# Attention stage: order of the q, k and v projections within each dilation group, and the waits that follow from it

A Trainium2 kernel in raw Bass, reviewed for correctness before it was run.

## The reference

~~~python
import math
import jax, jax.numpy as jnp
from jax import lax
import numpy as np
D_MODEL = 1024
BATCH = 1
SEQ = 512
DEPTH = 2
N_MIXERS = 2
DILATED_GROUPS = ((128, 1), (512, 4), (2048, 16))
N_DIL_GROUPS = len(DILATED_GROUPS)
A_HEADS = 16
A_HEAD_DIM = D_MODEL // A_HEADS
ATTN_BLOCK = 128
ROPE_THETA = 10000.0
GDN_HEADS = 8
GDN_HEAD_DIM = D_MODEL // GDN_HEADS
GDN_WIDTH = GDN_HEADS * GDN_HEAD_DIM
CONV_WIDTH = 4
GDN_CHUNK = 64
N_EXPERTS = 64
TOP_K = 8
N_EXPERT_GROUPS = 8
TOPK_GROUPS = 4
EXPERT_DIM = 256
SHARED_DIM = 256
ROUTED_SCALE = 2.5
MOE_BLOCK = 128
ALPHA = (2 * DEPTH) ** 0.25
BETA = (8 * DEPTH) ** -0.25
LN_EPS = 1e-5
RMS_EPS = 1e-6
kernel_name = "hybrid_dilated_attn_gdn_moe_deepnorm"
def layer_norm(x, g, b):
    xf = x.astype(jnp.float32)
    mu = jnp.mean(xf, -1, keepdims=True)
    var = jnp.mean(jnp.square(xf - mu), -1, keepdims=True)
    return ((xf - mu) * lax.rsqrt(var + LN_EPS) * g + b).astype(x.dtype)
def modulate(x, c, w_ada, b_ada):
    shift, scale, gate = jnp.split(c @ w_ada + b_ada, 3, axis=-1)
    h = x * (1.0 + scale[:, None, :]) + shift[:, None, :]
    return h, 1.0 + gate[:, None, :]
def deepnorm_residual(x, y, gate, g, b):
    return layer_norm(ALPHA * x + gate * y, g, b)
def rotary(t, positions):
    half = t.shape[-1] // 2
    inv_freq = ROPE_THETA ** (-jnp.arange(half, dtype=jnp.float32) / half)
    ang = positions.astype(jnp.float32)[..., None] * inv_freq
    cos = jnp.cos(ang)[:, :, None, :]
    sin = jnp.sin(ang)[:, :, None, :]
    t1 = t[..., :half].astype(jnp.float32)
    t2 = t[..., half:].astype(jnp.float32)
    return jnp.concatenate([t1 * cos - t2 * sin, t2 * cos + t1 * sin], axis=-1)
def dilated_window_attention(q, k, v, window, dil):
    B, H, S, hd = q.shape
    steps = window // dil
    assert steps <= ATTN_BLOCK
    span = dil * ATTN_BLOCK
    Sp = -(-S // span) * span
    L = Sp // dil
    nb = L // ATTN_BLOCK
    pad = ((0, 0), (0, 0), (0, Sp - S), (0, 0))
    def by_residue(t):
        return jnp.pad(t, pad).reshape(B, H, L, dil, hd).transpose(0, 1, 3, 2, 4)
    def kv_blocks(t):
        t = jnp.pad(by_residue(t), ((0, 0), (0, 0), (0, 0), (ATTN_BLOCK, 0), (0, 0)))
        t = t.reshape(B, H, dil, nb + 1, ATTN_BLOCK, hd)
        return jnp.concatenate([t[:, :, :, :-1], t[:, :, :, 1:]], axis=-2)
    qb = by_residue(q).reshape(B, H, dil, nb, ATTN_BLOCK, hd)
    kb = kv_blocks(k)
    vb = kv_blocks(v)
    s = jnp.einsum('bhrnqd,bhrnkd->bhrnqk', qb, kb)
    qi = jnp.arange(ATTN_BLOCK)[:, None]
    kj = jnp.arange(2 * ATTN_BLOCK)[None, :]
    dist = qi + ATTN_BLOCK - kj
    band = (dist >= 0) & (dist <= steps)
    before_start = (jnp.arange(nb)[:, None, None] == 0) & (kj[None] < ATTN_BLOCK)
    valid = band[None] & ~before_start
    s = jnp.where(valid, s, -jnp.inf)
    m = jnp.max(s, axis=-1, keepdims=True)
    p = jnp.exp(s - m)
    l = jnp.sum(p, axis=-1, keepdims=True)
    o = jnp.einsum('bhrnqk,bhrnkd->bhrnqd', p, vb) / l
    lse = (m + jnp.log(l))[..., 0]
    o = o.reshape(B, H, dil, L, hd).transpose(0, 1, 3, 2, 4).reshape(B, H, Sp, hd)[:, :, :S]
    lse = lse.reshape(B, H, dil, L).transpose(0, 1, 3, 2).reshape(B, H, Sp)[:, :, :S]
    return o, lse
def dilated_attention_mixer(h, positions, w_in, w_out):
    B, S, D = h.shape
    proj = (h @ w_in).reshape(B, S, N_DIL_GROUPS, 3, A_HEADS, A_HEAD_DIM)
    scale = A_HEAD_DIM ** -0.5
    outs, lses = [], []
    for gi, (window, dil) in enumerate(DILATED_GROUPS):
        q = (rotary(proj[:, :, gi, 0], positions) * scale).transpose(0, 2, 1, 3)
        k = rotary(proj[:, :, gi, 1], positions).transpose(0, 2, 1, 3)
        v = proj[:, :, gi, 2].astype(jnp.float32).transpose(0, 2, 1, 3)
        o, lse = dilated_window_attention(q, k, v, window, dil)
        outs.append(o)
        lses.append(lse)
    wts = jax.nn.softmax(jnp.stack(lses), axis=0)
    o = jnp.sum(wts[..., None] * jnp.stack(outs), axis=0)
    o = o.transpose(0, 2, 1, 3).reshape(B, S, A_HEADS * A_HEAD_DIM).astype(h.dtype)
    return o @ w_out
def causal_depthwise_conv(x, w):
    K = w.shape[0]
    S = x.shape[1]
    xp = jnp.pad(x, ((0, 0), (K - 1, 0), (0, 0)))
    y = xp[:, 0:S] * w[0]
    for j in range(1, K):
        y = y + xp[:, j:j + S] * w[j]
    return y
def l2_normalize(t):
    return t * lax.rsqrt(jnp.sum(jnp.square(t), -1, keepdims=True) + RMS_EPS)
def gated_delta_rule(q, k, v, g, beta):
    B, S, H, dk = q.shape
    dv = v.shape[-1]
    C = GDN_CHUNK
    N = S // C
    def chunks(t):
        t = jnp.moveaxis(t.astype(jnp.float32), 2, 1)
        return t.reshape((B, H, N, C) + t.shape[3:])
    q, k, v, g, beta = chunks(q), chunks(k), chunks(v), chunks(g), chunks(beta)
    gc = jnp.cumsum(g, axis=-1)
    causal = jnp.tril(jnp.ones((C, C), bool))
    strict = jnp.tril(jnp.ones((C, C), bool), -1)
    decay = jnp.exp(jnp.where(causal, gc[..., :, None] - gc[..., None, :], -jnp.inf))
    kb = k * beta[..., None]
    lower = jnp.where(strict, jnp.einsum('bhnid,bhnjd->bhnij', kb, k) * decay, 0.0)
    a_mat = lower + jnp.eye(C, dtype=jnp.float32)
    rhs = jnp.concatenate([v * beta[..., None], kb * jnp.exp(gc)[..., None]], axis=-1)
    sol = lax.linalg.triangular_solve(a_mat, rhs, left_side=True, lower=True,
                                      unit_diagonal=True)
    u, w = sol[..., :dv], sol[..., dv:]
    qk = jnp.einsum('bhnid,bhnjd->bhnij', q, k) * decay
    qg = q * jnp.exp(gc)[..., None]
    kdec = k * jnp.exp(gc[..., -1:] - gc)[..., None]
    glast = jnp.exp(gc[..., -1])
    def step(state, xs):
        u_n, w_n, qk_n, qg_n, kdec_n, gl_n = xs
        v_new = u_n - jnp.einsum('bhcd,bhde->bhce', w_n, state)
        o = (jnp.einsum('bhcd,bhde->bhce', qg_n, state)
             + jnp.einsum('bhij,bhje->bhie', qk_n, v_new))
        state = state * gl_n[..., None, None] + jnp.einsum('bhcd,bhce->bhde', kdec_n, v_new)
        return state, o
    xs = tuple(jnp.moveaxis(t, 2, 0) for t in (u, w, qk, qg, kdec, glast))
    _, o = lax.scan(step, jnp.zeros((B, H, dk, dv), jnp.float32), xs)
    return o.transpose(1, 0, 3, 2, 4).reshape(B, S, H, dv)
def gated_deltanet_mixer(h, w_in, conv_w, a_log, dt_bias, norm_w, w_out):
    B, S, D = h.shape
    H, dh, W = GDN_HEADS, GDN_HEAD_DIM, GDN_WIDTH
    proj = h @ w_in
    qkv = jax.nn.silu(causal_depthwise_conv(proj[..., :3 * W], conv_w))
    z = proj[..., 3 * W:4 * W].astype(jnp.float32).reshape(B, S, H, dh)
    a = proj[..., 4 * W:4 * W + H].astype(jnp.float32)
    b = proj[..., 4 * W + H:].astype(jnp.float32)
    qkv = qkv.astype(jnp.float32).reshape(B, S, 3, H, dh)
    q = l2_normalize(qkv[:, :, 0]) * dh ** -0.5
    k = l2_normalize(qkv[:, :, 1])
    v = qkv[:, :, 2]
    beta = jax.nn.sigmoid(b)
    g = -jnp.exp(a_log.astype(jnp.float32)) * jax.nn.softplus(a + dt_bias)
    o = gated_delta_rule(q, k, v, g, beta)
    o = o * lax.rsqrt(jnp.mean(jnp.square(o), -1, keepdims=True) + RMS_EPS) * norm_w
    o = o * jax.nn.silu(z)
    return o.reshape(B, S, W).astype(h.dtype) @ w_out
def swiglu(x, w1, w3, w2):
    return (jax.nn.silu(x @ w1) * (x @ w3)) @ w2
def moe(h, router_w, router_bias, w1, w3, w2, ws1, ws3, ws2):
    B, S, D = h.shape
    T = B * S
    xt = h.reshape(T, D)
    scores = jax.nn.sigmoid((xt @ router_w).astype(jnp.float32))
    biased = scores + router_bias.astype(jnp.float32)
    grp = biased.reshape(T, N_EXPERT_GROUPS, N_EXPERTS // N_EXPERT_GROUPS)
    gscore = jnp.sum(lax.top_k(grp, 2)[0], axis=-1)
    _, gidx = lax.top_k(gscore, TOPK_GROUPS)
    gmask = jnp.any(gidx[..., :, None] == jnp.arange(N_EXPERT_GROUPS), axis=-2)
    emask = jnp.repeat(gmask, N_EXPERTS // N_EXPERT_GROUPS, axis=-1)
    _, eidx = lax.top_k(jnp.where(emask, biased, -jnp.inf), TOP_K)
    gates = jnp.take_along_axis(scores, eidx, axis=-1)
    gates = gates / jnp.sum(gates, -1, keepdims=True) * ROUTED_SCALE
    n_assign = T * TOP_K
    flat_e = eidx.reshape(-1)
    flat_tok = jnp.repeat(jnp.arange(T, dtype=jnp.int32), TOP_K)
    flat_w = gates.reshape(-1)
    order = jnp.argsort(flat_e)
    se, stok, sw = flat_e[order], flat_tok[order], flat_w[order]
    counts = jnp.bincount(flat_e, length=N_EXPERTS)
    start = jnp.cumsum(counts) - counts
    padded = (counts + MOE_BLOCK - 1) // MOE_BLOCK * MOE_BLOCK
    pend = jnp.cumsum(padded)
    pstart = pend - padded
    dest = pstart[se] + jnp.arange(n_assign) - start[se]
    n_blocks = -(-n_assign // MOE_BLOCK) + N_EXPERTS
    P = n_blocks * MOE_BLOCK
    row_tok = jnp.full((P,), T, jnp.int32).at[dest].set(stok)
    row_w = jnp.zeros((P,), jnp.float32).at[dest].set(sw)
    blk_e = jnp.minimum(jnp.searchsorted(pend, jnp.arange(n_blocks) * MOE_BLOCK, side='right'),
                        N_EXPERTS - 1)
    x_pad = jnp.concatenate([xt, jnp.zeros((1, D), xt.dtype)], axis=0)
    def expert_block(acc, blk):
        tok, wt, e = blk
        y = swiglu(x_pad[tok], w1[e], w3[e], w2[e])
        return acc.at[tok].add(y * wt[:, None].astype(y.dtype)), None
    acc, _ = lax.scan(expert_block, jnp.zeros((T + 1, D), xt.dtype),
                      (row_tok.reshape(n_blocks, MOE_BLOCK),
                       row_w.reshape(n_blocks, MOE_BLOCK), blk_e))
    out = acc[:T] + swiglu(xt, ws1, ws3, ws2)
    return out.reshape(B, S, D)
def setup_inputs(seed: int = 0) -> dict:
    key = jax.random.key(seed)
    ks = jax.random.split(key, 24)
    D = D_MODEL
    n_a = (DEPTH + 1) // 2
    n_b = DEPTH // 2
    H = GDN_HEADS
    def nrm(k, shape, s):
        return jax.random.normal(k, shape, jnp.float32) * s
    x = nrm(ks[0], (BATCH, SEQ, D), 1.0)
    c = nrm(ks[1], (BATCH, D), 1.0)
    positions = jnp.broadcast_to(jnp.arange(SEQ, dtype=jnp.int32), (BATCH, SEQ))
    ada_w = nrm(ks[2], (DEPTH, 2, D, 3 * D), 0.1 * D ** -0.5)
    ada_b = nrm(ks[3], (DEPTH, 2, 3 * D), 0.02)
    ln_g = 1.0 + nrm(ks[4], (DEPTH, 2, D), 0.02)
    ln_b = nrm(ks[5], (DEPTH, 2, D), 0.02)
    attn_w_in = nrm(ks[6], (n_a, D, N_DIL_GROUPS * 3 * A_HEADS * A_HEAD_DIM), D ** -0.5)
    attn_w_out = nrm(ks[7], (n_a, A_HEADS * A_HEAD_DIM, D), BETA * (A_HEADS * A_HEAD_DIM) ** -0.5)
    gdn_w_in = nrm(ks[8], (n_b, D, 4 * GDN_WIDTH + 2 * H), D ** -0.5)
    gdn_conv_w = nrm(ks[9], (n_b, CONV_WIDTH, 3 * GDN_WIDTH), CONV_WIDTH ** -0.5)
    gdn_a_log = jnp.log(jax.random.uniform(ks[10], (n_b, H), jnp.float32, 1.0, 16.0))
    dt = jnp.exp(jax.random.uniform(ks[11], (n_b, H), jnp.float32,
                                    math.log(1e-3), math.log(1e-1)))
    gdn_dt_bias = jnp.log(jnp.expm1(dt))
    gdn_norm_w = 1.0 + nrm(ks[12], (n_b, GDN_HEAD_DIM), 0.02)
    gdn_w_out = nrm(ks[13], (n_b, GDN_WIDTH, D), BETA * GDN_WIDTH ** -0.5)
    router_w = nrm(ks[14], (DEPTH, D, N_EXPERTS), D ** -0.5)
    router_bias = nrm(ks[15], (DEPTH, N_EXPERTS), 0.01)
    expert_w1 = nrm(ks[16], (DEPTH, N_EXPERTS, D, EXPERT_DIM), D ** -0.5)
    expert_w3 = nrm(ks[17], (DEPTH, N_EXPERTS, D, EXPERT_DIM), D ** -0.5)
    expert_w2 = nrm(ks[18], (DEPTH, N_EXPERTS, EXPERT_DIM, D), BETA * EXPERT_DIM ** -0.5)
    shared_w1 = nrm(ks[19], (DEPTH, D, SHARED_DIM), D ** -0.5)
    shared_w3 = nrm(ks[20], (DEPTH, D, SHARED_DIM), D ** -0.5)
    shared_w2 = nrm(ks[21], (DEPTH, SHARED_DIM, D), BETA * SHARED_DIM ** -0.5)
    return {"x": x, "c": c, "positions": positions, "ada_w": ada_w, "ada_b": ada_b,
            "ln_g": ln_g, "ln_b": ln_b, "attn_w_in": attn_w_in, "attn_w_out": attn_w_out,
            "gdn_w_in": gdn_w_in, "gdn_conv_w": gdn_conv_w, "gdn_a_log": gdn_a_log,
            "gdn_dt_bias": gdn_dt_bias, "gdn_norm_w": gdn_norm_w, "gdn_w_out": gdn_w_out,
            "router_w": router_w, "router_bias": router_bias, "expert_w1": expert_w1,
            "expert_w3": expert_w3, "expert_w2": expert_w2, "shared_w1": shared_w1,
            "shared_w3": shared_w3, "shared_w2": shared_w2}
def reference(x, c, positions, ada_w, ada_b, ln_g, ln_b, attn_w_in, attn_w_out,
              gdn_w_in, gdn_conv_w, gdn_a_log, gdn_dt_bias, gdn_norm_w, gdn_w_out,
              router_w, router_bias, expert_w1, expert_w3, expert_w2,
              shared_w1, shared_w3, shared_w2):
    for i in range(DEPTH):
        j = i // N_MIXERS
        h, gate = modulate(x, c, ada_w[i, 0], ada_b[i, 0])
        if i % N_MIXERS == 0:
            y = dilated_attention_mixer(h, positions, attn_w_in[j], attn_w_out[j])
        else:
            y = gated_deltanet_mixer(h, gdn_w_in[j], gdn_conv_w[j], gdn_a_log[j],
                                     gdn_dt_bias[j], gdn_norm_w[j], gdn_w_out[j])
        x = deepnorm_residual(x, y, gate, ln_g[i, 0], ln_b[i, 0])
        h, gate = modulate(x, c, ada_w[i, 1], ada_b[i, 1])
        y = moe(h, router_w[i], router_bias[i], expert_w1[i], expert_w3[i], expert_w2[i],
                shared_w1[i], shared_w3[i], shared_w2[i])
        x = deepnorm_residual(x, y, gate, ln_g[i, 1], ln_b[i, 1])
    return x
_drawn_inputs = setup_inputs
def setup_inputs(seed=0):
    import zlib
    import numpy as np
    out = dict(_drawn_inputs(seed))
    spreads = {}
    factors = {'gdn_norm_w': 3.587}
    for name, (base, spread) in spreads.items():
        noise = np.random.default_rng([zlib.crc32(name.encode()), seed]).standard_normal(out[name].shape)
        drawn = base * np.exp(spread * noise) if base else spread * noise
        out[name] = __import__('jax').numpy.asarray(drawn.astype(out[name].dtype))
    for name, factor in factors.items():
        out[name] = (out[name] * factor).astype(out[name].dtype)
    return out
~~~

## The kernel before

This version passed the check below.

Parts that the change does not touch are left out, as marked.

~~~python
from contextlib import ExitStack
import numpy as np
import concourse.bass as bass
from concourse import mybir
F32 = mybir.dt.float32
BF16 = mybir.dt.bfloat16
I32 = mybir.dt.int32
U32 = mybir.dt.uint32
ALU = mybir.AluOpType
ACT = mybir.ActivationFunctionType
AX = mybir.AxisListType
P = 128
SEQ, D = 512, 1024
TT = SEQ // P
KT = D // P
DEPTH = 2
ALPHA = (2 * DEPTH) ** 0.25
LN_EPS, RMS_EPS = 1e-5, 1e-6
NEG = -1e30
HEADS, HD = 16, 64
GROUPS = 3
WINDOW0 = 128
QUADS = HEADS // 4
QF = 4 * HD
RES = 4
ROPE_THETA = 10000.0
GH, GD = 8, 128
CONV = 4
NE, TOPK, NG, TOPG = 64, 8, 8, 4
ED = 256
CAP = P
OVB = SEQ * TOPK // (CAP + 1)
ROUTED_SCALE = 2.5
class Stage:
    def __init__(self, nc, tag):
        self.nc, self.tag, self.ctx, self.sems = nc, tag, ExitStack(), []
    def sb(self, name, shape, dt=F32):
        return self.ctx.enter_context(self.nc.sbuf_tensor(f"{self.tag}_{name}", shape, dt))
    def ps(self, name, shape, dt=F32):
        return self.ctx.enter_context(self.nc.psum_tensor(f"{self.tag}_{name}", shape, dt))
    def sem(self, name):
        s = self.ctx.enter_context(self.nc.semaphore(f"{self.tag}_{name}"))
# ... lines 43 to 70 left out
def alloc_core(nc, ctx):
    c = Core()
    def sb(name, shape, dt=F32):
        return ctx.enter_context(nc.sbuf_tensor(f"core_{name}", shape, dt))
# ... lines 75 to 105 left out
class AdaRows:
    TURNS = 4
    QA = 3 * D // TURNS
# ... lines 109 to 162 left out
def norm_stage(nc, c, A, norm, mod, ada_rows=None, h_rows=None, out=None, weights=None):
    direct = mod is not None and ada_rows is None
    st = Stage(nc, f"norm{norm}")
    SLOTS = 2
# ... lines 167 to 294 left out
                        dve.wait_ge(x_ready[t], 1)
            if mod is not None:
                dve.wait_ge(h_ready, TT)
        if norm is not None:
            @block.gpsimd
            def _(pool):
                pool.wait_ge(rows_in, 32)
                for n, t in enumerate(on_pool):
                    pool.wait_ge(xn_ready, t + 1)
                    if mod is not None:
                        pool.wait_ge(h_ready, t + 1)
                    pool.tensor_tensor(xn[:, t], xn[:, t], g[:], ALU.mult).then_inc(pool_step, 1)
                    pool.wait_ge(pool_step, n + 1)
                    pool.tensor_tensor(c.x[:, t], xn[:, t], b[:], ALU.add).then_inc(x_ready[t], 1)
                for t in on_pool:
                    pool.wait_ge(x_ready[t], 1)
        @block.tensor
        def _(pe):
            if direct:
                pe.wait_ge(spread, 1)
                for k in range(KT):
                    pe.wait_ge(w_in[k % SLOTS], 16 * (k // SLOTS + 1))
                    for n in range(6):
                        last = nc.tensor.matmul(ada_ps[n][:], cb[:, k], w[:, k % SLOTS, n * 512:(n + 1) * 512],
                                                start=k == 0, stop=k == KT - 1)
                    last.then_inc(w_used if k < KT - 1 else ada_sum, 1)
            if mod is not None:
                for t in range(TT):
                    pe.wait_ge(h_ready, t + 1)
                    for q in range(2):
                        if t:
                            pe.wait_ge(laid, 2 * t - 1 + q)
                        for k in range(4):
                            last = nc.tensor.transpose(tp[q][:, k], h[:, t, 4 * q + k::KT], c.ident[:])
                        last.then_inc(turned, 1)
    st.close()
def attention_stage(nc, c, A, ada_rows):
    st = Stage(nc, "attn")
    SLOTS = 3
    CH = 3 * GROUPS
    NPROJ = 2 * CH
    PC = 2 * SLOTS
    NROT = 4 * GROUPS
    UNITS = 4 * RES
    KEYS = SEQ + 2 * P
    C1, C2 = 6.28125, float(np.float32(0.0019350051879882812))
    C3 = float(2 * np.pi - C1 - C2)
    ROUND = 12582912.0
    w = st.sb("w", [P, SLOTS, KT, QF])
    v = st.sb("v", [P, GROUPS, TT, QF])
    q = st.sb("q", [P, GROUPS, 2, 2, SEQ])
    k = st.sb("k", [P, GROUPS, 2, SEQ])
    raw = st.sb("raw", [P, 2, SEQ])
    swp = st.sb("swp", [P, 2, SEQ])
    rot = st.sb("rot", [P, 2, SEQ])
    cos = st.sb("cos", [P, SEQ])
    sin = st.sb("sin", [P, SEQ])
    mask = st.sb("mask", [P, RES, KEYS])
    sm = st.sb("sm", [P, 2, KEYS])
    prob = st.sb("prob", [P, 2, KEYS])
    probT = st.sb("probT", [P, 2, KEYS])
    o = st.sb("o", [P, 2, P])
    oT = st.sb("oT", [P, KT, SEQ])
    small = st.sb("small", [P, 12])
    top = small[:, 0:2]
    bias = small[:, 2:4]
    den = small[:, 4:8]
    rden = small[:, 8:12]
    freq = st.sb("freq", [P, 2])
    halfpi = st.sb("halfpi", [P, 1])
    pos = st.sb("pos", [P, SEQ], I32)
    diff = st.sb("diff", [P, P], I32)
    ada = AdaRows(nc, c, st, A, (1, 2), ada_rows, 2)
    proj = [st.ps(f"proj{n}", [P, 512]) for n in range(2)]
    sc = st.ps("sc", [P, 1024])
    tp = st.ps("tp", [P, 8, P])
    pv = st.ps("pv", [P, 512])
    po = st.ps("po", [P, 512])
    sem = st.sem
    w_in = [sem(f"w_in{n}") for n in range(SLOTS)]
    proj_done, proj_free = sem("proj_done"), sem("proj_free")
    raw_ready, rot_done = sem("raw_ready"), sem("rot_done")
    swp_in = [sem(f"swp_in{n}") for n in range(2)]
    sc_done, sm_ready, bias_ready, p_ready = sem("sc_done"), sem("sm_ready"), sem("bias_ready"), sem("p_ready")
    tp_done, pT_ready, pv_done, o_ready = sem("tp_done"), sem("pT_ready"), sem("pv_done"), sem("o_ready")
    oT_done, oT_ready = sem("oT_done"), sem("oT_ready")
    dve_step, pool_step, tables_in, angle_ready = sem("dve_step"), sem("pool_step"), sem("tables_in"), sem("angle_ready")
    sin_ready, diff_ready, parity_ready, mask_ready = sem("sin_ready"), sem("diff_ready"), sem("parity_ready"), sem("mask_ready")
    turn_seen = sem("turn_seen")
    y_done, y_used = sem("y_done"), sem("y_used")
    DVE_T = NROT // 2 + 2 * NROT + UNITS
    half = HD // 2
    f = np.arange(P)
    table = np.stack([ROPE_THETA ** (-(f % half).astype(np.float32) / np.float32(half)),
                      np.where(f % HD < half, -1.0, 1.0)], 1).astype(np.float32)
    table_dram = nc.inline_tensor(table, "rope_table")
    w_dram = A["attn_w_in"][0].rearrange("(p k) (g s n) -> p k g s n", k=KT, g=GROUPS, s=3)
    wo_dram = A["attn_w_out"][0].rearrange("(k p) n -> p k n", p=P)
    side = [pv[:, P:P + ada.QA // 2], po[:, P:P + ada.QA // 2]]
    chunks = [(g, s) for g in range(GROUPS) for s in (2, 0, 1)]
    with nc.Block() as block:
        @block.sync
        def _(sp):
            sp.sem_inc(ada.stored, 16)
            with sp.Fori(0, QUADS) as i:
                ada.load_bias(sp, i)
                for n, (g, s) in enumerate(chunks):
                    sp.wait_ge(proj_done, NPROJ * i + 2 * n + 2)
                    sp.sem_inc(turn_seen, 1)
                    sp.dma_start(w[:, n % SLOTS], w_dram[:, :, g, s, bass.ds(i * QF, QF)]).then_inc(w_in[n % SLOTS], 16)
                ada.store(sp, i)
            for n in range(4):
                if n < SLOTS:
                    sp.wait_ge(proj_done, NPROJ * QUADS + 2 * n + 2)
                else:
                    sp.wait_ge(y_done, TT * (n - SLOTS + 1))
                sp.dma_start(w[:, n % SLOTS], wo_dram[:, :, n * QF:(n + 1) * QF]).then_inc(w_in[n % SLOTS], 16)
            sp.wait_ge(ada.stored, 16 * QUADS + 16)
        @block.scalar
        def _(act):
            act.sem_inc(proj_free, 2)
            act.sem_inc(pT_ready, 1)
            act.dma_start(pos[:], A["positions"][0].rearrange("(a n) -> a n", a=1).partition_broadcast(P)).then_inc(tables_in, 16)
            act.dma_start(freq[:], table_dram.ap()).then_inc(tables_in, 16)
            act.wait_ge(angle_ready, 2)
            nc.scalar.activation(sin[:], raw[:, 0], ACT.Sin).then_inc(sin_ready, 1)
            nc.scalar.activation(cos[:], raw[:, 1], ACT.Sin, scale=-1.0, bias=halfpi[:]).then_inc(sin_ready, 1)
            with act.Fori(0, QUADS) as i:
                n = m = 0
                for g, s in chunks:
                    for half_ in range(2):
                        act.wait_ge(proj_done, NPROJ * i + n + 1 + PC)
                        if s == 2:
                            nc.scalar.copy(v[:, g, 2 * half_:2 * half_ + 2, :],
                                           proj[n % 2][:].rearrange("p (t f) -> p t f", f=QF)).then_inc(proj_free, 1)
                        else:
                            act.wait_ge(rot_done, NROT * i + m + 1)
                            nc.scalar.copy(raw[:, m % 2], proj[n % 2][:]).then_inc(proj_free, 1)
                            act.wait_ge(proj_free, NPROJ * i + n + 3)
                            for d in range(4):
                                e = d ^ 1
                                act.dma_start(swp[32 * d:32 * d + 32, m % 2], raw[32 * e:32 * e + 32, m % 2])\
                                   .then_inc(swp_in[m % 2], 16)
                            m += 1
                        n += 1
                for step in range(UNITS + 1):
                    u = step - 1
                    if u >= 0:
                        act.wait_ge(tp_done, UNITS * i + u + 3)
                        act.wait_ge(pv_done, UNITS * i + u + 1)
                        nc.scalar.copy(probT[:, u % 2], tp[:, 0:6].rearrange("p b q -> p (b q)")).then_inc(pT_ready, 1)
                    u = step
                    if u < UNITS:
                        act.wait_ge(bias_ready, UNITS * i + u + 1)
                        act.wait_ge(tp_done, UNITS * i + u + 1)
                        nc.scalar.activation(prob[:, u % 2], sm[:, u % 2], ACT.Exp, bias=bias[:, u % 2:u % 2 + 1],
                                             scale=HD ** -0.5, accum_out=den[:, u % 4:u % 4 + 1]).then_inc(p_ready, 1)
        @block.gpsimd
        def _(pool):
            ch = Chain(pool, pool_step)
            ch.do(pool.iota(diff[:], pattern=[[-1, P]], base=P, channel_multiplier=1))
            ch.do(pool.memset(mask[:, :, 0:SEQ + P], 0.0))
            ch.sync()
            pool.sem_inc(diff_ready, 1)
            pool.wait_ge(parity_ready, 1)
            for t in range(2):
                m = mask[:, 0, SEQ + t * P:SEQ + (t + 1) * P]
                ch.do(pool.affine_select(out=m, in_=m, compare_op=ALU.is_ge, fill=NEG, base=0,
                                         pattern=[[-1, P]], channel_multiplier=1))
            ch.sync()
            for r in range(RES):
                m = mask[:, r, 0:SEQ]
                if r:
                    ch.do(pool.tensor_copy(mask[:, r, SEQ:KEYS], mask[:, 0, SEQ:KEYS]))
                ch.do(pool.affine_select(out=m, in_=m, compare_op=ALU.is_ge, fill=NEG, base=r,
                                         pattern=[[-1, SEQ]], channel_multiplier=RES))
                ch.sync()
                pool.affine_select(out=m, in_=m, compare_op=ALU.is_ge, fill=NEG, base=WINDOW0 - r,
                                   pattern=[[1, SEQ]], channel_multiplier=-RES).then_inc(mask_ready, 1)
            pool.wait_ge(mask_ready, RES)
            with pool.Fori(0, QUADS) as i:
                for j in range(ada.steps):
                    ada.load(pool, i, j)
        @block.vector
        def _(dve):
            dve.sem_inc(rot_done, 2)
            dve.sem_inc(sm_ready, 1)
            dve.sem_inc(o_ready, 1)
            ada.credits(dve)
            ch = Chain(dve, dve_step)
            ch.do(nc.vector.memset(q[:], 0.0))
            ch.do(nc.vector.memset(halfpi[:], float(np.pi / 2)))
            dve.wait_ge(pool_step, 2)
            ch.do(nc.vector.tensor_single_scalar(diff[:], diff[:], 3, ALU.bitwise_and))
            ch.sync()
            nc.vector.tensor_scalar(mask[:, 0, SEQ + P:KEYS], diff[:], 0.0, NEG, ALU.not_equal, ALU.mult).then_inc(parity_ready, 1)
            dve.wait_ge(tables_in, 32)
            ang, turns, rest = raw[:, 1], swp[:, 0], raw[:, 0]
            ch.do(nc.vector.tensor_scalar(ang, pos[:], freq[:, 0:1], None, ALU.mult))
            ch.sync()
            ch.do(nc.vector.tensor_scalar(turns, ang, float(1 / (2 * np.pi)), ROUND, ALU.mult, ALU.add))
            ch.sync()
            ch.do(nc.vector.tensor_scalar(turns, turns, ROUND, None, ALU.subtract))
            ch.sync()
            for part, src in ((C1, ang), (C2, rest), (C3, rest)):
                ch.do(nc.vector.scalar_tensor_tensor(out=rest, in0=turns, scalar=-part, in1=src, op0=ALU.mult, op1=ALU.add))
                ch.sync()
            lim = 3.1415925
            nc.vector.tensor_scalar(rest, rest, lim, -lim, ALU.min, ALU.max).then_inc(angle_ready, 1)
            dve.wait_ge(angle_ready, 1)
            nc.vector.scalar_tensor_tensor(out=ang, in0=rest, scalar=-1.0, in1=rest, op0=ALU.mult, op1=ALU.max).then_inc(angle_ready, 1)
            dve.wait_ge(sin_ready, 2)
            ch.do(nc.vector.tensor_scalar(sin[:], sin[:], freq[:, 1:2], None, ALU.mult))
            dve.wait_ge(mask_ready, RES)
            ch.sync()
            first = ch.n
            with dve.Fori(0, QUADS) as i:
                ch = Chain(dve, dve_step, DVE_T * i + first)
                m = 0
                for g in range(GROUPS):
                    for s in range(2):
                        for pair in range(2):
                            dve.wait_ge(proj_free, NPROJ * i + 2 * 3 * g + 2 * (s + 1) + pair + 3)
                            ch.do(nc.vector.tensor_tensor(rot[:, 0], raw[:, m % 2], cos[:], ALU.mult))
                            dve.wait_ge(swp_in[m % 2], 64 * (NROT // 2) * i + 64 * (m // 2 + 1))
                            ch.do(nc.vector.tensor_tensor(rot[:, 1], swp[:, m % 2], sin[:], ALU.mult))
                            ch.sync()
                            a = rot[:, 0].rearrange("p (j r) -> p j r", r=RES)
                            b = rot[:, 1].rearrange("p (j r) -> p j r", r=RES)
                            if s == 0:
                                for hh in range(2):
                                    rows = slice(HD * hh, HD * hh + HD)
                                    to = q[rows, g, pair, hh].rearrange("p (r j) -> p j r", r=RES)
                                    ins = nc.vector.tensor_tensor(to, a[rows], b[rows], ALU.add)
                                    if hh == 0:
                                        ch.do(ins)
                            else:
                                to = k[:, g, pair]
                                if g == 0:
                                    ins = nc.vector.tensor_tensor(to, rot[:, 0], rot[:, 1], ALU.add)
                                else:
                                    ins = nc.vector.tensor_tensor(to.rearrange("p (r j) -> p j r", r=RES), a, b, ALU.add)
                            ins.then_inc(rot_done, 1)
                            dve.wait_ge(rot_done, NROT * i + m + 3)
                            m += 1
                            if m <= 8:
                                ada.add(dve, i, 2 * m - 2)
                                ada.add(dve, i, 2 * m - 1)
                            if m in (8, 12):
                                ada.finish(dve, i, m // 4 - 2, side)
                for step in range(UNITS + 4):
                    u = step
                    if u < UNITS:
                        r = u // 2 % RES
                        if u:
                            dve.wait_ge(mask_ready, RES)
                        dve.wait_ge(sc_done, UNITS * i + u + 1)
                        dve.wait_ge(p_ready, UNITS * i + u + 1)
                        if u == 0:
                            dve.sem_inc(turn_seen, 1)
                        nc.vector.tensor_tensor_reduce(sm[:, u % 2], sc[:, 0:KEYS], mask[:, r], 1.0, -3e38,
                                                       ALU.add, ALU.max, top[:, u % 2:u % 2 + 1]).then_inc(sm_ready, 1)
                        dve.wait_ge(sm_ready, UNITS * i + u + 2)
                        nc.vector.tensor_scalar(bias[:, u % 2:u % 2 + 1], top[:, u % 2:u % 2 + 1], -HD ** -0.5, None,
                                                ALU.mult).then_inc(bias_ready, 1)
                    u = step - 2
                    if 0 <= u < UNITS:
                        hh, slot = u % 2, u // 2 % 2
                        dve.wait_ge(p_ready, UNITS * i + u + 3)
                        ch.do(nc.vector.reciprocal(rden[:, u % 4:u % 4 + 1], den[:, u % 4:u % 4 + 1]))
                        dve.wait_ge(pv_done, UNITS * i + u + 3)
                        ch.sync()
                        nc.vector.tensor_scalar(o[:, slot, HD * hh:HD * hh + HD], pv[:, HD * hh:HD * hh + HD],
                                                rden[:, u % 4:u % 4 + 1], None, ALU.mult).then_inc(o_ready, 1)
                    u = step - 3
                    if u >= 0 and u % 2:
                        pair, r = u // 8, u // 2 % RES
                        dve.wait_ge(oT_done, UNITS // 2 * i + u // 2 + 1)
                        nc.vector.tensor_scalar(oT[:, bass.ds(2 * i + pair, 1), r::RES].rearrange("p a q -> p (a q)"),
                                                po[:, 0:P], 1.0, None, ALU.mult).then_inc(oT_ready, 1)
                assert DVE_T == ch.n, ch.n
            out = Chain(dve, dve_step, DVE_T * QUADS + first)
            for n in range(4):
                for t in range(TT):
                    j = n * TT + t
                    cols = slice(n * QF, (n + 1) * QF)
                    dve.wait_ge(y_done, j + 1)
                    nc.vector.scalar_tensor_tensor(out=rot[:, j % 2, 0:QF], in0=c.ada[:, 2, cols], scalar=1.0,
                                                   in1=proj[j % 2][:, 0:QF], op0=ALU.add, op1=ALU.mult).then_inc(y_used, 1)
                    dve.wait_ge(y_used, j + 1)
                    out.do(nc.vector.scalar_tensor_tensor(out=c.x[:, t, cols], in0=c.x[:, t, cols], scalar=ALPHA,
                                                          in1=rot[:, j % 2, 0:QF], op0=ALU.mult, op1=ALU.add))
                    out.sync()
        @block.tensor
        def _(pe):
            pe.sem_inc(proj_done, PC)
            pe.sem_inc(tp_done, 2)
            pe.sem_inc(pv_done, 2)
            pe.sem_inc(p_ready, 2)
            with pe.Fori(0, QUADS) as i:
                n = 0
                for j, (g, s) in enumerate(chunks):
                    pe.wait_ge(w_in[j % SLOTS], 16 * (CH // SLOTS) * i + 16 * (j // SLOTS + 1))
                    for half_ in range(2):
                        pe.wait_ge(proj_free, NPROJ * i + n + 1)
                        if s == 2:
                            for t in range(2 * half_, 2 * half_ + 2):
                                toks = slice(t * P, (t + 1) * P) if g == 0 else slice(t, SEQ, RES)
                                for kk in range(KT):
                                    last = nc.tensor.matmul(proj[n % 2][:, t % 2 * QF:(t % 2 + 1) * QF],
                                                            c.hT[:, kk, toks], w[:, j % SLOTS, kk], start=kk == 0, stop=kk == KT - 1)
                        else:
                            for kk in range(KT):
                                last = nc.tensor.matmul(proj[n % 2][:], w[:, j % SLOTS, kk, half_ * P:(half_ + 1) * P],
                                                        c.hT[:, kk, :], start=kk == 0, stop=kk == KT - 1)
                        last.then_inc(proj_done, 1)
                        n += 1
                        if n == 2 * 6:
                            ada.total(pe, i, 0, side)
                pe.wait_ge(ada.ready, 4 * i + 2)
                ada.total(pe, i, 1, side)
                for step in range(UNITS + 4):
                    u = step
                    if u < UNITS:
                        pair, r, hh = u // 8, u // 2 % RES, u % 2
                        if u == 0:
                            pe.wait_ge(rot_done, NROT * (i + 1) + 2)
                        pe.wait_ge(sm_ready, UNITS * i + u + 1)
                        qs = [q[:, g, pair, hh, r * P:(r + 1) * P] for g in range(GROUPS)]
                        nc.tensor.matmul(sc[:, 0:SEQ], qs[0], k[:, 0, pair], start=True, stop=True)
                        for g in (1, 2):
                            last = nc.tensor.matmul(sc[:, SEQ + (g - 1) * P:SEQ + g * P], qs[g],
                                                    k[:, g, pair, r * P:(r + 1) * P], start=True, stop=True)
                        last.then_inc(sc_done, 1)
                    u = step - 1
                    if 0 <= u < UNITS:
                        pe.wait_ge(p_ready, UNITS * i + u + 3)
                        pe.wait_ge(pT_ready, UNITS * i + u + 1)
                        for b in range(6):
                            last = nc.tensor.transpose(tp[:, b], prob[:, u % 2, b * P:(b + 1) * P], c.ident[:])
                        last.then_inc(tp_done, 1)
                    u = step - 2
                    if 0 <= u < UNITS:
                        pair, r = u // 8, u // 2 % RES
                        pe.wait_ge(pT_ready, UNITS * i + u + 2)
                        pe.wait_ge(o_ready, UNITS * i + u + 1)
                        if u == 0:
                            pe.wait_ge(ada.ready, 4 * i + 4)
                        for b in range(6):
                            g, t = (0, b) if b < 4 else (b - 3, r)
                            last = nc.tensor.matmul(pv[:, 0:P], probT[:, u % 2, b * P:(b + 1) * P],
                                                    v[:, g, t, pair * P:(pair + 1) * P], start=b == 0, stop=b == 5)
                        last.then_inc(pv_done, 1)
                    u = step - 3
                    if u >= 0 and u % 2:
                        pe.wait_ge(o_ready, UNITS * i + u + 2)
                        if u > 1:
                            pe.wait_ge(oT_ready, UNITS // 2 * i + u // 2)
                        nc.tensor.transpose(po[:, 0:P], o[:, u // 2 % 2], c.ident[:]).then_inc(oT_done, 1)
                pe.wait_ge(oT_ready, UNITS // 2 * (i + 1))
            for n in range(4):
                pe.wait_ge(w_in[n % SLOTS], 16 * (CH // SLOTS) * QUADS + 16 * (n // SLOTS + 1))
                for t in range(TT):
                    j = n * TT + t
                    if j >= 2:
                        pe.wait_ge(y_used, j - 1)
                    for kk in range(KT):
                        last = nc.tensor.matmul(proj[j % 2][:, 0:QF], oT[:, kk, t * P:(t + 1) * P], w[:, n % SLOTS, kk],
                                                start=kk == 0, stop=kk == KT - 1)
                    last.then_inc(y_done, 1)
    st.close(gathers=True)
class ExpertWeights:
    EARLY = 3
    def __init__(self, nc, A, l):
        self.nc, self.A, self.l = nc, A, l
        self.st = st = Stage(nc, f"weights{l}")
        self.w13 = st.sb("w13", [P, 4, 2, KT, ED])
        self.w2 = st.sb("w2", [P, 2, 2, D])
        self.rw = st.sb("rw", [P, KT, NE])
        self.rb = st.sb("rb", [P, NE])
        self.w13_in = [st.sem(f"w13_in{n}") for n in range(4)]
        self.w2_in = [st.sem(f"w2_in{n}") for n in range(2)]
        self.router_in = st.sem("router_in")
        self.h_out = st.sem("h_out")
        self.h = self.w13[:, 3].rearrange("p a k n -> p (a k n)").rearrange("p (t d) -> p t d", d=D)
        self.up_dram = [A[n][l].rearrange("e (p k) n -> p e (k n)", k=KT) for n in ("expert_w1", "expert_w3")]
        self.down_dram = A["expert_w2"][l].rearrange("e (p k) n -> p e (k n)", k=2)
    def up_slot(self, slot, a):
        return self.w13[:, slot, a].rearrange("p k n -> p (k n)")
    def down_slot(self, slot):
        return self.w2[:, slot].rearrange("p k n -> p (k n)")
    def load_up(self, sp, e, slot, done):
        for a, src in enumerate(self.up_dram):
            sp.dma_start(self.up_slot(slot, a), src[:, bass.ds(e, 1)].rearrange("p a n -> p (a n)")).then_inc(done, 16)
    def load_down(self, sp, e, slot, done):
        sp.dma_start(self.down_slot(slot), self.down_dram[:, bass.ds(e, 1)].rearrange("p a n -> p (a n)")).then_inc(done, 16)
    def load_early(self, sp):
        sp.dma_start(self.rw[:], self.A["router_w"][self.l].rearrange("(p k) n -> p k n", k=KT)).then_inc(self.router_in, 16)
        sp.dma_start(self.rb[:], self.A["router_bias"][self.l].rearrange("(a n) -> a n", a=1).partition_broadcast(P))\
            .then_inc(self.router_in, 16)
        for e in range(self.EARLY):
            self.load_up(sp, e, e, self.w13_in[e])
            if e < 2:
                self.load_down(sp, e, e, self.w2_in[e])
def moe_stage(nc, c, A, l, h_rows, y_rows, ew):
    st = Stage(nc, f"moe{l}")
    BIG = 1e5
    PICKED = 1e30
    F2 = 2 * ED
    w13, w2, rw, rb, w13_in, w2_in, router_in = ew.w13, ew.w2, ew.rw, ew.rb, ew.w13_in, ew.w2_in, ew.router_in
    xg = st.sb("xg", [P, 2, D])
    xT = st.sb("xT", [P, 2, KT, P])
    act_s = st.sb("act_s", [P, 2, F2])
    hh = st.sb("hh", [P, 2, ED])
    hT2 = st.sb("hT2", [P, 2, 2, P])
    ysb = st.sb("ysb", [P, 2, D])
    acc = st.sb("acc", [P, 2, D])
    lgT = st.sb("lgT", [NE, SEQ])
    sg = st.sb("sg", [P, TT, NE])
    biased = st.sb("biased", [P, TT, NE])
    g8 = st.sb("g8", [P, TT, NG, 8])
    gpad = st.sb("gpad", [P, TT, 16])
    grep = st.sb("grep", [P, TT, 8])
    gm = st.sb("gm", [P, TT, 16])
    v8 = st.sb("v8", [P, TT, 8])
    left = st.sb("left", [P, TT, NE])
    sel = st.sb("sel", [P, TT, NE], BF16)
    self32 = st.sb("self32", [P, TT, NE])
    kth = st.sb("kth", [P, TT, NE])
    hot = st.sb("hot", [P, TOPK, NE])
    gate = st.sb("gate", [P, TT, TOPK])
    gsum = st.sb("gsum", [P, TT])
    pos = st.sb("pos", [P, TT, NE])
    cnt = st.sb("cnt", [P, NE])
    nov = st.sb("nov", [P, NE])
    incl = st.sb("incl", [P, NE])
    ind = st.sb("ind", [P, OVB, NE])
    ovf = st.sb("ovf", [P, 2, OVB])
    ovi = st.sb("ovi", [1, OVB + 1], I32)
    ii = st.sb("ii", [P, P], I32)
    iota = st.sb("iota", [P, P])
    pidx = st.sb("pidx", [P, TT, 2], I32)
    tokf = st.sb("tokf", [P, TT, 2])
    num = st.sb("num", [P, TT, NE, 5], BF16)
    offs = st.sb("offs", [P, 5], BF16)
    onesb = st.sb("onesb", [P, P], BF16)
    before = st.sb("before", [P, P], BF16)
# ... lines 742 to 767 left out
    YG = 2
    NYG = 4
# ... lines 770 to 774 left out
    FIRST, LAST = "first", "last"
# ... lines 776 to 1248 left out
def delta_stage(nc, c, A, ada_rows):
    st = Stage(nc, "gdn")
    HP = 2
    TURNS = GH // HP
    PF = HP * GD
    KINDS = 4
    K_, Q_, V_, Z_ = 1, 0, 2, 3
    NCONV = 3 * HP
    W = GH * GD
    TH = TT * GH
    BASE = 16
    LEVELS = (16, 32, 64)
# ... lines 1261 to 1275 left out
    G_, NGC, NBEG, KD, BE, NBE, GL = range(7)
# ... lines 1277 to 1283 left out
    S = st.sb("S", [P, HP, 2, P])
# ... lines 1285 to 1293 left out
    BELOW, ABOVE, LINK, CAUSAL = 0, 1, 2, 5
# ... lines 1295 to 1297 left out
    w_in = [sem(f"w_in{n}") for n in range(2)]
    proj_done, proj_free, silu_ready, conv_ready = sem("proj_done"), sem("proj_free"), sem("silu_ready"), sem("conv_ready")
    ab_done, ab_copied, ab_turned, conv_turned = sem("ab_done"), sem("ab_copied"), sem("ab_turned"), sem("conv_turned")
    x_ready, act_small, g_ready, gc_done, kd_arg, tab_ready = (sem("x_ready"), sem("act_small"), sem("g_ready"), sem("gc_done"),
# ... lines 1302 to 1335 left out
    with nc.Block() as block:
# ... lines 1337 to 1355 left out
        def _(act):
# ... lines 1357 to 1360 left out
            act.dma_start(masks[:], mask_dram.ap().rearrange("p (m n) -> p m n", n=P)).then_inc(small_in, 16)
            act.sem_inc(proj_free, 2)
            act.wait_ge(ab_done, 1)
            nc.scalar.copy(abT, pre[0][0:2 * GH, :]).then_inc(ab_copied, 1)
# ... lines 1365 to 1380 left out
            with act.Fori(0, TURNS) as i:
                def copy_raw(m):
                    act.wait_ge(proj_done, 2 * KINDS * i + m + 5)
                    act.wait_ge(conv_ready, NCONV * i + m + 1)
                    nc.scalar.copy(raw[:, m % 2, CONV - 1:], pj[m % 2][:]).then_inc(proj_free, 1)
                def silu(m, dst):
                    act.wait_ge(conv_ready, NCONV * i + m + 3)
# ... lines 1388 to 1411 left out
                for h in range(HP):
                    act.wait_ge(proj_done, 2 * KINDS * i + 6 + h + 5)
                    nc.scalar.activation(flat(zs[h]), pj[h][:], ACT.Silu).then_inc(proj_free, 1)
                for s, (pd, qd) in enumerate(((P1, Q1), (P0, Q0), (P1, None))):
                    for h in range(HP):
# ... lines 1417 to 1478 left out
        def _(dve):
# ... lines 1480 to 1523 left out
            with dve.Fori(0, TURNS) as i:
                def conv(m, kind):
                    dve.wait_ge(proj_free, 2 * KINDS * i + m + 3)
                    dve.wait_ge(silu_ready, NCONV * i + m + 1)
                    for j in range(CONV):
# ... lines 1529 to 1618 left out
        def _(pe):
# ... lines 1620 to 1636 left out
            NW = CONV * 3 * GH
# ... lines 1638 to 1645 left out
            with pe.Fori(0, TURNS) as i:
                def proj(m):
                    n, h = m // 2, m % 2
                    if h == 0:
                        pe.wait_ge(w_in[n % 2], 32 * i + 16 * (n // 2) + 16)
                    pe.wait_ge(proj_free, 2 * KINDS * i + m + 1)
                    for k in range(KT):
                        last = nc.tensor.matmul(pj[h][:], w[:, n % 2, k, h * P:(h + 1) * P], c.hT[:, k], start=k == 0, stop=k == KT - 1)
# ... lines 1654 to 1717 left out
                for h in range(HP):
# ... lines 1719 to 1721 left out
                    each(ps[h][2], lambda t: kbe[h][:, t], lambda t: E0[h][:, t]).then_inc(w_done, 1)
                pe.wait_ge(proj_free, 2 * KINDS * i + 10)
                ada.total(pe, i, 0, side)
                for t in range(TT):
# ... lines 1726 to 1751 left out
            for n in range(4):
                pe.wait_ge(w_in[n % 2], 32 * TURNS + 16 * (n // 2) + 16)
                for t in range(TT):
# ... lines 1755 to 1757 left out
                    else:
                        pe.wait_ge(proj_free, 2 * KINDS * TURNS + 2)
                    for k in range(KT):
                        last = nc.tensor.matmul(pj[j % 2][:, 0:PF], oT[:, k, t * P:(t + 1) * P], w[:, n % 2, k],
# ... lines 1762 to 1764 left out
def build(nc, A, out):
    h_rows = nc.dram_tensor("h_rows", (SEQ, D), F32).ap()
    y_rows = nc.dram_tensor("y_rows", (SEQ * TOPK, D), F32).ap()
    ada_rows = nc.dram_tensor("ada_rows", (2 * DEPTH, 3 * D), F32).ap()
# ... lines 1769 to 1782 left out
_INS = ("x", "c", "positions", "ada_w", "ada_b", "ln_g", "ln_b", "attn_w_in", "attn_w_out", "gdn_w_in", "gdn_conv_w",
        "gdn_a_log", "gdn_dt_bias", "gdn_norm_w", "gdn_w_out", "router_w", "router_bias", "expert_w1", "expert_w3",
        "expert_w2", "shared_w1", "shared_w3", "shared_w2")
def kernel(**inputs):
# ... lines 1787 to 1790 left out
    for name in _INS:
        a = np.ascontiguousarray(inputs[name])
        arrays[f"in_{name}_dram"] = a
        A[name] = nc.dram_tensor(f"in_{name}_dram", a.shape, mybir.dt.from_np(a.dtype), kind="ExternalInput").ap()
    out = nc.dram_tensor("out_dram", (1, SEQ, D), F32, kind="ExternalOutput").ap()
# ... lines 1796 to 1799 left out
~~~

## The change

In every trip the attention stage projects q and k of a dilation group before v, where it used to project v first. The rotary work on VectorE and the half-swap DMAs can then run while TensorE is still projecting v, so the first scores of a trip wait less for the last rotation. The VectorE wait on `proj_free` is renumbered for the new order. TensorE gains a wait on `proj_free` before the first value product of each trip, because v is now the last thing ScalarE copies out.

~~~diff
--- before.py
+++ after.py
@@ -390,9 +390,9 @@
     table_dram = nc.inline_tensor(table, "rope_table")
     w_dram = A["attn_w_in"][0].rearrange("(p k) (g s n) -> p k g s n", k=KT, g=GROUPS, s=3)
     wo_dram = A["attn_w_out"][0].rearrange("(k p) n -> p k n", p=P)
     side = [pv[:, P:P + ada.QA // 2], po[:, P:P + ada.QA // 2]]
-    chunks = [(g, s) for g in range(GROUPS) for s in (2, 0, 1)]
+    chunks = [(g, s) for g in range(GROUPS) for s in range(3)]
     with nc.Block() as block:
         @block.sync
         def _(sp):
             sp.sem_inc(ada.stored, 16)
@@ -513,9 +513,9 @@
                 m = 0
                 for g in range(GROUPS):
                     for s in range(2):
                         for pair in range(2):
-                            dve.wait_ge(proj_free, NPROJ * i + 2 * 3 * g + 2 * (s + 1) + pair + 3)
+                            dve.wait_ge(proj_free, NPROJ * i + 2 * (3 * g + s) + pair + 3)
                             ch.do(nc.vector.tensor_tensor(rot[:, 0], raw[:, m % 2], cos[:], ALU.mult))
                             dve.wait_ge(swp_in[m % 2], 64 * (NROT // 2) * i + 64 * (m // 2 + 1))
                             ch.do(nc.vector.tensor_tensor(rot[:, 1], swp[:, m % 2], sin[:], ALU.mult))
                             ch.sync()
@@ -638,8 +638,9 @@
                         pair, r = u // 8, u // 2 % RES
                         pe.wait_ge(pT_ready, UNITS * i + u + 2)
                         pe.wait_ge(o_ready, UNITS * i + u + 1)
                         if u == 0:
+                            pe.wait_ge(proj_free, NPROJ * (i + 1) + 2)
                             pe.wait_ge(ada.ready, 4 * i + 4)
                         for b in range(6):
                             g, t = (0, b) if b < 4 else (b - 3, r)
                             last = nc.tensor.matmul(pv[:, 0:P], probT[:, u % 2, b * P:(b + 1) * P],
~~~

## The check

The check is the build for the chip, then a run in the instruction-level simulator with its race detector on. The run must end, and the outputs must be finite and agree with the reference within bounds. The ways it can end:

A. it passes
B. a data race: two accesses to the same memory (SBUF, PSUM or DRAM) that nothing orders, a PSUM bank conflict among them
C. a semaphore race: a wait that different increments can meet, or an increment or clear that is not ordered with a wait and can change what the wait sees
D. deadlock or hang: instructions wait on each other for ever, whether the build finds the cycle, the simulator stops, or the run times out
E. NaN or inf turns up in an output or on the way
F. wrong values: finite, but they differ from the reference by more than the check allows
G. a read of memory that was never written or still holds another tile's data, or an access out of bounds
H. the build refuses the kernel: no space, an operand or instruction that the hardware rules do not allow, or a check of the builder such as low-precision accumulation
I. the chip stops the program with an error

## The review, before the run

**Renumbered wait.** ScalarE adds 1 to `proj_free` per half, on top of an initial 2, so copy n of trip i is finished at 18i + n + 3. With `s in range(3)`, the half for (g, s, pair) is n = 2(3g + s) + pair. The new `2 * (3 * g + s) + pair + 3` matches. For g=2, s=1, pair=1, n is 15 and the wait is 18i + 18. Safe.

**v, read after write.** The v halves are now n = 4,5, 10,11 and 16,17, so `rot_done` no longer implies that they landed. `pe.wait_ge(proj_free, NPROJ * (i + 1) + 2)` equals 18(i+1) + 2, which is all 18 copies of the trip. Safe.

**v, write after read.** A v copy of trip i+1 waits on `proj_done` from matmuls that TensorE issues after `pe.wait_ge(oT_ready, UNITS // 2 * (i + 1))`. The old value products are over by then. Safe.

**proj banks.** In the loop, half n waits for copy n-2 regardless of kind. After the loop, j = 0 and 1 write both banks with no wait of their own. Their last readers are now the v copies 16 and 17, which the new wait of the last trip covers. Safe.

**raw and swp inside the loop.** The copy for m waits `rot_done` ≥ 12i + m + 1, meaning rotation m-2 is over, across the trip boundary too. That rotation had waited for all four swap DMAs (64 counts). `swp_in` counts depend on m only. Safe.

**Weights.** SP and TensorE both walk `chunks`, and SP loads by (g, s). With `PC` = 6, the wait `2 * n + 2` means chunk n-3 is done. Four trips end at 72 + 6, and the `wo` loads agree. Safe.

**Deadlock.**
- `ada.total(pe, i, 0, side)` still comes after 12 halves, which is still eight rotated halves.
- Half 11 needs copy 9 (m=7), which needs rotation 5. `ada.finish` on VectorE comes after rotation 7, so there is no cycle.
- Half 17 needs copy 15 (m=11), which needs rotation 9. That follows the first `finish`, whose total TensorE issued at n=12.
- The new wait needs copies 16 and 17, whose matmuls precede it. ScalarE makes both before its first Exp. No cycle.

**Semaphore race.** Only ScalarE increments `proj_free`, and nothing inside the block clears it. The new wait asks for the trip's final value, and the next increment needs a later TensorE matmul. Safe.

**Numerics and layout.** v's token slices, the q/k permutation, `probT` blocks and PSUM start flags are unchanged.

**Least trust: the first trip's `raw[:, 0]`.** The tables borrow `raw` as scratch. ScalarE runs `activation(sin[:], raw[:, 0], ACT.Sin)`, then the cosine from `raw[:, 1]`. Its first loop instruction used to be a v copy. By the time q reached `raw`, its `proj_done` wait depended through TensorE on v copy 0, so Sin was known complete.

Now the first copy is q into `raw[:, 0]`. Its waits are `proj_done` ≥ 7 and `rot_done` ≥ 1. TensorE's half 0 needs only the weights and `proj_free` ≥ 1, the latter given by the initial `sem_inc`, and `rot_done` starts at 2. No semaphore carries Sin's completion; there is no `act.wait_ge(sin_ready, ...)`.

What remains is ScalarE program order: a read, then a write, with the cosine activation between. The Trainium skill's PSUM page calls the ScalarE queue strict FIFO. The hazard its VectorE page measures on one engine is read-after-write, which this is not. A detector that demands a semaphore even for same-engine write-after-read would report it. `dve.wait_ge(rot_done, NROT * i + m + 3)` guards just such a case on VectorE, so the author may have met that rule.

The other borrowed regions are closed. `act.wait_ge(angle_ready, 2)` covers VectorE's last use of `turns` (`swp[:, 0]`) and `rest`. `raw[:, 1]` is written only after ScalarE waits for `proj_free` ≥ 3, its own copy 0, which follows the cosine.

Chances: A 56, B 33, C 2, D 3, E 1, F 2, G 1, H 2, I 0.

Forecast: A

## The result

The version failed with a data race.

~~~text
RaceCondition: Single-core race (core 0)
WRITE(attn_raw) without proper synchronization with prior op READ(attn_raw) which is Activation instruction #12, but this WRITE is only synchronized with Activation instructions through #9.
Prior Instruction I-414 : ACT Activation wait:S[attn_angle_ready]>=2 out=[dt.float32@attn_sin_set:[[512, 128], [1, 512]]] in=[dt.float32@attn_raw_set:[[1024, 128], [1, 512]], 0, 1, 0] func=ActivationFunctionType.Sin  update:S[attn_sin_ready]++1
Current Instruction I-431 : ACT TensorCopy wait:S[attn_rot_done]>=R[Activation_tmp_428] out=[dt.float32@attn_raw_set:[[1024, 128], [1, 512]]] in=[dt.float32@attn_proj0_set:[[512, 128], [1, 512]]]  update:S[attn_proj_free]++1
~~~

## The repair

A later version passed the same check. Against the failing version:

~~~diff
--- before.py
+++ after.py
@@ -413,18 +413,19 @@
         @block.scalar
         def _(act):
             act.sem_inc(proj_free, 2)
             act.sem_inc(pT_ready, 1)
             act.dma_start(pos[:], A["positions"][0].rearrange("(a n) -> a n", a=1).partition_broadcast(P)).then_inc(tables_in, 16)
             act.dma_start(freq[:], table_dram.ap()).then_inc(tables_in, 16)
             act.wait_ge(angle_ready, 2)
             nc.scalar.activation(sin[:], raw[:, 0], ACT.Sin).then_inc(sin_ready, 1)
             nc.scalar.activation(cos[:], raw[:, 1], ACT.Sin, scale=-1.0, bias=halfpi[:]).then_inc(sin_ready, 1)
+            act.wait_ge(sin_ready, 2)
             with act.Fori(0, QUADS) as i:
                 n = m = 0
                 for g, s in chunks:
                     for half_ in range(2):
                         act.wait_ge(proj_done, NPROJ * i + n + 1 + PC)
                         if s == 2:
                             nc.scalar.copy(v[:, g, 2 * half_:2 * half_ + 2, :],
                                            proj[n % 2][:].rearrange("p (t f) -> p t f", f=QF)).then_inc(proj_free, 1)
                         else:
~~~

## Why

**The fault.** `raw` is scratch for the angle tables before the loop and the buffer for q and k inside it. `nc.scalar.activation(sin[:], raw[:, 0], ACT.Sin)` reads slot 0. The first rotary copy, `nc.scalar.copy(raw[:, m % 2], proj[n % 2][:])`, overwrites that slot. Both are ScalarE instructions, and after the change nothing that ScalarE waits on between them shows that the Sin has finished.

**Before the change.** With `s in (2, 0, 1)`, n = 0 and 1 were v copies, which do not touch `raw`. The first q copy came at n = 2 and waited for `proj_done` ≥ 3 + 6 = 9, so it needed TensorE's half 2. That half needs `proj_free` ≥ 3. ScalarE's own `sem_inc` gives only 2, so the third count is v copy 0, issued after both activations. The order of Sin and q copy rested on this path through TensorE.

**After the change.** With `s in range(3)`, the q copy is n = 0, m = 0. Its waits in the first trip are:
- `act.wait_ge(proj_done, NPROJ * i + n + 1 + PC)`, value 7. TensorE's half 0 needs the weights and `proj_free` ≥ 1, which the starting 2 already meets.
- `act.wait_ge(rot_done, NROT * i + m + 1)`, value 1. `dve.sem_inc(rot_done, 2)` already meets it.

Up to this write Sin's completion is carried by `sin_ready` alone, and in this version only VectorE waits on that. So the tool finds the write ordered behind Activation instructions "through #9", while the Sin is #12.

**Which copy it is.** I-431 reads `attn_proj0`, writes `attn_raw` at the start of the row and waits on `attn_rot_done`, which fits every even m, m = 0 among them. Its wait value sits in a register, so the text shows neither m nor the trip. It must be copy 0 of the first trip. After copy 0 ScalarE executes `act.wait_ge(proj_free, NPROJ * i + n + 3)`, value 3, which only copy 0 can meet. Every later write of `raw` is therefore ordered behind both activations.

**The repair.** It is one line before the loop, `act.wait_ge(sin_ready, 2)`. Each of the two activations adds 1, nothing else does, and so 2 means both are complete. Every copy of the loop then follows both reads of `raw`. This supplies the missing order rather than hiding the report. It cannot deadlock, since both activations are already issued when ScalarE reaches it.

The new projection order, the renumbered VectorE wait and TensorE's new `pe.wait_ge(proj_free, NPROJ * (i + 1) + 2)` stand unchanged in the version that passed. None of them needed correction; the new order only removed the detour that had been ordering the two instructions.

**Not settled.** The message does not show which instruction #9 is. Waiting for `sin_ready` ≥ 1 might satisfy the detector too (not run). No run shows the timing gain of the new order.

## On a chip

Probably only the checker objects, though no chip run is shown. By the Trainium skill, ScalarE's queue is strict FIFO (the PSUM page) and back-to-back activations overlap by about 93 ns (ScalarE: Activation LUTs); the cosine over 512 elements with a pointer bias, about 700 ns by that page's formula, stands between the Sin's read and the overwrite. That the read is over in time is an inference, since no page measures a same-engine write after a read on ScalarE.

## The review in hindsight

The review found the cause exactly. It named `raw[:, 0]` in the first trip, worked out that `proj_done` ≥ 7 and `rot_done` ≥ 1 are met without the Sin, and wrote "No semaphore carries Sin's completion". It then forecast A, with 33 for B.

The sentence "What remains is ScalarE program order: a read, then a write, with the cosine activation between" is right. The step that went wrong is forecasting A from it, by the appeal to FIFO order and to read-after-write as the hazard measured on one engine. That argues about the chip, while the check was a race detector. The review named a detector that would report the pair, but held it more likely, without support, that this one accepts program order on one engine for a write after a read.

The code pointed the other way. `dve.wait_ge(rot_done, NROT * i + m + 3)` makes VectorE wait for its own adds, which read `rot`, before the next rotation writes `rot[:, 0]`. The review quoted that very line as a sign of such a rule and did not let it decide. Its own account of the earlier version also showed that the old path did carry Sin's completion, so the change had removed an order that the passing version had.

The other findings (counts, v, the banks, deadlock) agree with the repaired version, which passed with those lines unchanged.

## What to carry to other kernels

When work is reordered, list for each buffer used as scratch before a loop which instruction of the loop now writes it first, and find the semaphore that carries the completion of each earlier scratch access to that writer. An order that used to come by way of another engine can vanish although no wait at the writer was edited. This race detector asks for a completion wait or an explicit drain even when reader and writer are compute instructions on the same engine, so FIFO order does not close the question. Starting credits on a semaphore can make the first trip's waits say nothing about work before the loop, so trace that trip separately.
